# A change to a kernel

A Trainium2 kernel in Tile. Each change is traced through the code before it is run; then its result is given, and at the end why.

## The inputs

From the reference program:

~~~python
D_MODEL = 1024
BATCH = 1
SEQ = 1024
DEPTH = 1
CHUNK = 64
D_MIX = D_MODEL
GLA_W = D_MIX // 2
GLA_HEADS = 4
GLA_DV = GLA_W // GLA_HEADS
GLA_DK = GLA_DV // 2
GLA_QK_W = GLA_HEADS * GLA_DK
GLA_GATE_RANK = 16
GLA_GATE_TAU = 16.0
HGRN_W = D_MIX // 4
HGRN_HEADS = 4
HGRN_DV = HGRN_W // HGRN_HEADS
HGRN_DK = 64
HGRN_QK_W = HGRN_HEADS * HGRN_DK
SB_W = D_MIX - GLA_W - HGRN_W
SB_HEADS = 4
SB_DH = SB_W // SB_HEADS
SB_BLOCK = 128
IN_WIDTHS = (GLA_QK_W, GLA_QK_W, GLA_W, GLA_GATE_RANK, GLA_W,
             HGRN_QK_W, HGRN_QK_W, HGRN_W, HGRN_W,
             SB_W, SB_W, SB_W, SB_W)
D_IN = sum(IN_WIDTHS)
EPS = 1e-6
ATT_HEADS = 8
ATT_KV_HEADS = 2
ATT_HEAD_DIM = 64
ATT_GROUP = ATT_HEADS // ATT_KV_HEADS
WINDOW = 128
BLOCK = 128
ML_HEADS = 4
ML_HEAD_DIM = 128
ML_CHUNK = 64
CONV_WIDTH = 4
MEM_LEN = 256
X_HEADS = 4
X_HEAD_DIM = 128
N_GROUPS = 4
EXPERTS_PER_GROUP = 8
N_EXPERTS = N_GROUPS * EXPERTS_PER_GROUP
TOP_K = 2
D_EXPERT = 512
MOE_BLOCK = 128
def setup_inputs(seed=0):
    out = dict(first_inputs(seed))
    for name, value in second_inputs(seed + 1).items():
        if name != "x":
            out[name + "_2"] = value
    return out
def setup_inputs(seed=0):
    import zlib
    import numpy as np
    out = dict(_drawn_inputs(seed))
    spreads = {}
    factors = {'b_gla_gate': 3.055,
     'conv_b_2': 7.19,
     'norm_att_out_2': 3.36,
     'norm_ml_out_2': 3.345,
     'norm_cross_2': 8.0,
     'norm_mem_2': 8.0,
     'b_router_group_2': 30.904,
     'b_router_expert_2': 40.912,
     'norm_final_2': 7.913,
     'norm_ffn_2': 8.0}
    for name, (base, spread) in spreads.items():
        noise = np.random.default_rng([zlib.crc32(name.encode()), seed]).standard_normal(out[name].shape)
        drawn = base * np.exp(spread * noise) if base else spread * noise
        out[name] = __import__('jax').numpy.asarray(drawn.astype(out[name].dtype))
    for name, factor in factors.items():
        out[name] = (out[name] * factor).astype(out[name].dtype)
    return out
~~~

## The kernel

This version passes the check below. Parts that the changes do not touch are left out, as marked.

~~~python
import math
from contextlib import ExitStack
import concourse.bass as bass
import concourse.tile as tile
from concourse import mybir
from concourse._compat import with_exitstack
from concourse.masks import make_identity
F32 = mybir.dt.float32
F32R = mybir.dt.float32r
I32 = mybir.dt.int32
U8 = mybir.dt.uint8
BF16 = mybir.dt.bfloat16
# ... lines 13 to 17 left out
S = 1024
D = 1024
# ... lines 20 to 29 left out
):
    nc = tc.nc
    pe, act, dve, pool, sp = nc.tensor, nc.scalar, nc.vector, nc.gpsimd, nc.sync
    def A(o, i, f, **kw):
        act.activation(out=o, in_=i, func=f, **kw)
    def TT(o, a, b, op, eng=None):
        (eng or dve).tensor_tensor(out=o, in0=a, in1=b, op=op)
# ... lines 37 to 41 left out
    def STT(o, a, s, b, op0, op1, **kw):
        dve.scalar_tensor_tensor(out=o, in0=a, scalar=s, in1=b, op0=op0, op1=op1, **kw)
    MUL, ADD, SUB, MAX, MIN, POW = (
        ALU.mult, ALU.add, ALU.subtract, ALU.max, ALU.min, ALU.pow)
# ... lines 46 to 67 left out
    def vec_cols(v, n, eng=None):
        a = col(n)
        (eng or sp).dma_start(out=a, in_=v.rearrange("(k p) -> p k", p=128))
# ... lines 71 to 77 left out
    def split(hi, lo, src, scale=None):
# ... lines 79 to 84 left out
    def slab(parts, k, n):
        raw = wp.tile([128, 1024], F32, name="raw", tag="raw", bufs=2)
# ... lines 87 to 92 left out
        p_, s_ = (wp, 2) if len(wps) == 1 or n_w[0] % 3 < 2 else (wps[1], 1)
        n_w[0] += 1
        hi = p_.tile([128, 1024], F32R, name="whi", tag="whi", bufs=s_)
        lo = p_.tile([128, 1024], F32R, name="wlo", tag="wlo", bufs=s_)
# ... lines 97 to 111 left out
    def proj_fm(hT, parts, n=128, k=8):
# ... lines 113 to 117 left out
    def proj_tm(hT, w, c0, done, kk=8, n=256, bk=None):
# ... lines 119 to 122 left out
        def part(j, k0):
            o = os_[j]
            for k in range(k0, k0 + step):
                for a in range(2):
                    ts_ = slice((2 * j + a) * 128, (2 * j + a + 1) * 128)
                    hi, lo = ws[k // step]
# ... lines 129 to 162 left out
        A(r, ms, AF.Ln, bias=epsc[0:o.shape[0]])
        A(r, r, AF.Exp, scale=-0.5)
# ... lines 165 to 169 left out
        A(junk, xt, AF.Square, scale=float(n) ** -0.5, accum_out=ss)
# ... lines 171 to 173 left out
    def feat(srcs, scale=None, bias=None, n=HALF, ks=range(8)):
        out_ = []
        for k in ks:
# ... lines 177 to 179 left out
            hi, lo = fslice(n)
# ... lines 181 to 190 left out
    def mix2_rows(h):
        xr = load_rows(u_d, h)
        for t, xt in enumerate(xr):
# ... lines 194 to 197 left out
    def cross_rows(h):
        xr = load_rows(x2_d, h)
        for t, xt in enumerate(xr):
            TS(xt, xt, rms[:, 1, 4 * h + t:4 * h + t + 1], MUL)
        return xr
    def rows_of(h, t, n=1):
        return slice(h * HALF + t * 128, h * HALF + (t + n) * 128)
    def load_rows(src, h, n=4, tag="xt", bufs=4, p=None, after=None):
        xr = []
        for t in range(n):
            xt = (p or nx).tile([128, D], F32, name=tag, tag=tag, bufs=bufs)
# ... lines 209 to 214 left out
    def resid_out(h, yT, w, kk, src, dst, kind, mul=None, pre=None, wide=None):
        sq = st.tile([128, 4, 4], F32, name="sqs", tag="sqs", bufs=2)
        rest_ = []
        for n in range(4):
            cs_ = slice(n * 256, (n + 1) * 256)
# ... lines 220 to 283 left out
    A(cs, cs, AF.Ln, bias=1.0)
    A(cs, cs, AF.Exp, scale=-1.0)
# ... lines 286 to 290 left out
    G = 2
    wl_raw = wp.tile([128, 1024], F32, name="raw", tag="raw", bufs=2)[:, 0:128].rearrange("p (k n) -> p k n", k=8)
# ... lines 293 to 317 left out
    def ada_gate():
        for n in range(2):
# ... lines 320 to 323 left out
            for k0 in range(0, 8, 2):
                raw = wp.tile([128, 1024], F32, name="raw", tag="raw", bufs=2)
# ... lines 326 to 332 left out
    with ExitStack() as ad_stack:
# ... lines 334 to 336 left out
        for g in range(G):
            was.append([])
            for i in range(8):
                raw = adp.tile([128, 2, 1024 // G], F32, name="wa", tag="wa", bufs=8 * G)
# ... lines 341 to 353 left out
        for k in range(8):
# ... lines 355 to 371 left out
            hi, lo = fslice()
# ... lines 373 to 390 left out
        with tc.high_priority(offset=800):
# ... lines 392 to 396 left out
    def gla_levels(key, h, q, k, sp_, v, dv, cexp, write):
# ... lines 398 to 468 left out
        TT(d.rearrange("p (c t) -> p c t", t=128), P3, P3[:, :, 127:128].to_broadcast([128, 4, 128]), SUB, eng=pool)
        kd = a1.tile([128, HALF], F32, name="kd", tag="kp", bufs=2)
        A(kd, d, AF.Exp, scale=cexp)
        TT(kd, k, kd, MUL)
        qs = a1.tile([128, HALF], F32, name="qs", tag="E", bufs=3)
        A(qs, P, AF.Exp, scale=-cexp)
        TT(qs, q, qs, MUL)
        dec = a1.tile([128, 4], F32, name="dec", tag="dec", bufs=2)
        A(dec, P[:, 127::128], AF.Exp, scale=-cexp)
# ... lines 478 to 481 left out
        A(kt.rearrange("p c d -> p (c d)"), o, AF.Copy)
# ... lines 483 to 487 left out
        before = []
        for ch in range(4):
            s0 = states.get(key)
            before.append(s0)
# ... lines 492 to 497 left out
            else:
                STT(s1, s0, dec[:, ch:ch + 1], up[:, ch, 0:dv], MUL, ADD)
            states[key] = s1
        def last():
            ov = atb2()[:, :, 0:4 * dv].rearrange("p h (c n) -> p h c n", c=4)
            for ch in range(4):
                for hh in range(2):
                    r = slice(64 * hh, 64 * hh + 64)
# ... lines 506 to 512 left out
    def norm_out(y, ov, f0, dv, gated):
        ss = st.tile([128, 8], F32, name="ss8", tag="ss4", bufs=4)
        for hh in range(2):
            sq = st.tile([128, 512], F32, name="sq", tag="ft", bufs=2)
            A(sq[:, 0:4 * dv], ov[:, hh].rearrange("p c n -> p (c n)"), AF.Square, scale=float(dv) ** -0.5)
# ... lines 518 to 524 left out
        for hh in range(2):
            for ch in range(4):
                yv = y[:, ch, f0 + hh * dv:f0 + (hh + 1) * dv]
                STT(yv, ov[:, hh, ch], ss[:, 4 * hh + ch:4 * hh + ch + 1], yv, MUL, MUL)
    def silu(o, src, mul=False):
# ... lines 530 to 534 left out
        else:
            A(o, src, AF.Copy)
        A(ev, ev, AF.Exp)
        A(ev, ev, AF.Ln, bias=1.0)
        A(ev, ev, AF.Exp, scale=-1.0)
# ... lines 540 to 542 left out
    def memory_rows():
        nmm = vec_cols(norm_mem_2[0], 8)
        mr = load_rows(mem_2[0], 0, 2)
        for xt in mr:
            r = rstd_of(xt, D, junk_tile())
            TS(xt, xt, r, MUL)
        for k in range(8):
# ... lines 550 to 553 left out
            mT.append((t[:, 0], t[:, 1]))
    def memory_out(i, t):
        sp.dma_start(out=mem_d[i], in_=t.bitcast(F32))
# ... lines 557 to 567 left out
    def first_mixer(h, hT, ahead):
# ... lines 569 to 572 left out
        def values(c0):
            v = a1.tile([128, 4, 256], F32, name="vv", tag="vv", bufs=2)
            proj_tm(hT, w_in[0], c0, lambda i, b: A(v[:, 2 * i:2 * i + 2], b, AF.Copy))
# ... lines 576 to 594 left out
        A(lrs, lr[0:32], AF.Copy)
        sps = []
        for pr in range(2):
# ... lines 598 to 600 left out
            s_ = a1.tile([128, HALF], F32, name="sp", tag="sp", bufs=2)
# ... lines 602 to 604 left out
            STT(s_, g, nbg[:, pr:pr + 1], e, ADD, MAX)
            sps.append(s_)
        qc = a1.tile([128, 2, HALF], F32, name="qc", tag="qc", bufs=1)
        for j in range(2):
            fm(2576 + 128 * j, lambda b, j=j: A(qc[:, j], b, AF.Copy, scale=0.125))
            fm(2832 + 128 * j, lambda b, j=j: A(kc_full[:, j, h * HALF:(h + 1) * HALF], b, AF.Copy))
        proj_tm(hT, w_in[0], 3088, lambda i, b: A(vc_full[:, 4 * h + 2 * i:4 * h + 2 * i + 2], b, AF.Copy))
        y_sb = ytile()
        for t in range(4):
            with tc.high_priority(offset=0):
# ... lines 615 to 617 left out
                for pr in range(2):
                    carry = [None, None]
                    for s0 in range((n // 4) * 4, -1, -4):
                        ns = min(4, n + 1 - s0)
                        w = ns * 128
                        for hh in range(2):
                            r = slice(64 * hh, 64 * hh + 64)
# ... lines 625 to 629 left out
                            A(z[:, 0:w], zp[:, 0:w], AF.Copy)
                            if s0 + ns - 1 == n:
                                dg = slice(w - 128, w)
# ... lines 633 to 636 left out
                            TT(cu[:, 0:w], z[:, 0:w], e[:, 0:w], SUB, eng=pool)
# ... lines 638 to 646 left out
                            TT(z[:, 0:w], z[:, 0:w], cu[:, 0:w], SUB, eng=pool)
# ... lines 648 to 658 left out
                A(y_sb[:, t], os_[:, 0:256], AF.Copy)
        def qk(c0, c1):
            q = a1.tile([128, HALF], F32, name="q", tag="q", bufs=2)
            k = a1.tile([128, HALF], F32, name="k", tag="k", bufs=2)
            fm(c0, lambda b: A(q, b, AF.Copy, scale=0.125))
            fm(c1, lambda b: A(k, b, AF.Copy))
# ... lines 665 to 679 left out
        def qk_b(pr):
# ... lines 681 to 683 left out
            s_ = a1.tile([128, HALF], F32, name="sp", tag="sp", bufs=2)
            def forget(b):
                e = a1.tile([128, HALF], F32, name="spe", tag="E", bufs=3)
                d = a1.tile([128, HALF], F32, name="spx", tag="d", bufs=2)
                A(k, b, AF.Copy)
                TS(e, b, -1.0, MUL, 40.0, MIN)
                A(e, e, AF.Exp)
                A(d, e, AF.Ln, scale=lb[:, pr:pr + 1], bias=1.0)
                A(e, e, AF.Ln, bias=1.0)
                STT(s_, k, -1.0, e, MUL, MAX)
                STT(k, k, -1.0, s_, MUL, SUB)
# ... lines 695 to 728 left out
    def second_rows():
        xt = load_rows(x[0], 1)
        for x_ in xt:
            r = rstd_of(x_, D, junk_tile())
            TS(x_, x_, r, MUL)
        return xt
    yT = first_mixer(0, hT0, early(second_rows, scale=scc, bias=shc))
    sp.dma_start(out=fnw, in_=final_norm_w.partition_broadcast(128))
    for a_, v_ in ((nmx, norm_mix_2), (ncr, norm_cross_2)):
        sp.dma_start(out=a_, in_=v_[0].rearrange("(k p) -> p k", p=128))
# ... lines 739 to 741 left out
    yT = first_mixer(1, hT, early(lambda: mix2_rows(0), scale=nmx))
# ... lines 743 to 749 left out
    wps.append(mkpool("wp2", wp2_stack))
    x3_d = tc.dram_tile([S, D], F32)
# ... lines 752 to 754 left out
    sp.dma_start(out=nco[:, 0:4], in_=norm_att_out_2[0].rearrange("(k p) -> p k", p=128))
    sp.dma_start(out=nco[:, 4:8], in_=norm_ml_out_2[0].rearrange("(k p) -> p k", p=128))
    cvb = vec_cols(conv_b_2[0], 8)
    cvw = a2.tile([128, 4, 8], F32, name="cvw")
    for j in range(4):
        sp.dma_start(out=cvw[:, j], in_=conv_w_2[0, j].rearrange("(k p) -> p k", p=128))
    bgt = col(1)
    pool.memset(bgt, 0.0)
    sp.dma_start(out=bgt[0:4], in_=b_gates_2[0, 0:4].rearrange("(p o) -> p o", o=1))
    sp.dma_start(out=bgt[32:36], in_=b_gates_2[0, 4:8].rearrange("(p o) -> p o", o=1))
    sinks = col(8)
    sp.dma_start(out=sinks, in_=att_sinks_2[0].partition_broadcast(128))
    wg = a2.tile([128, 8, 64], F32R, name="wg")
    wgl = a2.tile([128, 8, 64], F32R, name="wgl")
    wg_raw = wp.tile([128, 1024], F32, name="raw", tag="raw", bufs=2)[:, 0:512].rearrange("p (k n) -> p k n", k=8)
    pool.memset(wg_raw, 0.0)
    sp.dma_start(out=wg_raw[:, :, 0:4], in_=kview(w_in_2[0])[:, :, 2816:2820])
    sp.dma_start(out=wg_raw[:, :, 32:36], in_=kview(w_in_2[0])[:, :, 2820:2824])
# ... lines 773 to 791 left out
    def first_norm(h):
        def pre(xp, t, cs_):
            for a in range(2):
                STT(xp[:, a], xp[:, a], rms[:, 0, 4 * h + t + a:4 * h + t + a + 1], fnw[:, cs_], MUL, MUL)
        return pre
    pools = {}
    def mt(shape, name, tag, bufs, dt=F32):
        return pools["mix"].tile(shape, dt, name=name, tag=tag, bufs=bufs)
    def mlstm(h, hT, y, yT, ahead):
# ... lines 801 to 813 left out
        A(e, e, AF.Ln, bias=1.0)
# ... lines 815 to 823 left out
        for nm, r_ in (("B", B), ("A", Ar)):
            rowc[nm] = a2.tile([4, 1], F32, name="rc" + nm, tag="rc" + nm, bufs=2)
            pool.tensor_copy(out=rowc[nm], in_=r_[:, HALF - 1:HALF])
# ... lines 827 to 834 left out
        A(ct, o[:, 0:256].rearrange("p (c n) -> p c n", c=4), AF.Copy)
        v = mt([128, 4, 4, 129], "mv", "mv", 1)
        pool.memset(v[:, :, :, 128:129], 1.0)
        for j in range(2):
            proj_tm(hT, w_in_2[0], 1792 + 256 * j,
                    lambda i, b, j=j: [A(v[:, 2 * i + t, 2 * j:2 * j + 2, 0:128], b[:, t].rearrange(
                        "p (h n) -> p h n", h=2), AF.Copy) for t in range(2)])
# ... lines 842 to 847 left out
        def conv(f, dst):
            b = proj_fm(hT, [win[:, :, 768 + 128 * f:768 + 128 * f + 128]])
            raw = mt([128, HALF + 3], "cr", "cr", 2)
            pool.tensor_copy(out=raw[:, 0:3], in_=hist[:, f])
            A(raw[:, 3:], b, AF.Copy)
            pool.tensor_copy(out=hist[:, f], in_=raw[:, HALF:HALF + 3])
            acc = mt([128, HALF], "ca", "ca", 2)
            A(acc, raw[:, 0:HALF], AF.Identity, scale=cvw[:, 0, f:f + 1], bias=cvb[:, f:f + 1])
            for j in range(1, 4):
                STT(acc, raw[:, j:j + HALF], cvw[:, j, f:f + 1], acc, MUL, ADD)
            e_ = mt([128, HALF], "ce", "ce", 1)
            TS(e_, acc, -1.0, MUL, 40.0, MIN, eng=pool)
            A(e_, e_, AF.Exp)
            A(e_, e_, AF.Ln, bias=1.0)
            A(e_, e_, AF.Exp, scale=-1.0)
            TT(dst, acc, e_, MUL, eng=pool)
        def step_a(hd, q, k):
# ... lines 865 to 871 left out
            for ch in range(4):
                cs_ = slice(ch * 128, (ch + 1) * 128)
                A(dt[:, ch], bc[:, cs_], AF.Exp, scale=-1.0, bias=acol[:, ch:ch + 1])
                A(qf[:, cs_], bc[:, cs_], AF.Exp, scale=-1.0, bias=aend[:, hd, ch:ch + 1])
# ... lines 876 to 883 left out
            for ch in range(4):
                cs_ = slice(ch * 128, (ch + 1) * 128)
                pe.matmul(out=sc[:, cs_], lhsT=k[:, cs_], rhs=q[:, cs_], start=True, stop=True)
            p_ = mt([128, 4, 128], "mp", "mp", 2)
            TT(p_, sc.rearrange("p (c t) -> p c t", c=4), dt, MUL)
# ... lines 889 to 892 left out
            return p_, kt, qf, wk
        def step_b(hd, p_, kt, qf, wk):
# ... lines 895 to 899 left out
            for ch in range(4):
                u = up[ch // 2][:, (ch % 2) * 129:(ch % 2) * 129 + 129]
                s0 = ml_state[hd]
                before.append(s0)
# ... lines 904 to 906 left out
                else:
                    STT(s1, s0, wk[:, 4 + ch:5 + ch], u, MUL, ADD)
                ml_state[hd] = s1
            for a in range(2):
                ov = bank("ml", 2)
                for ch in (2 * a, 2 * a + 1):
                    cs_ = slice(ch * 128, (ch + 1) * 128)
                    o = ov[:, (ch % 2) * 129:(ch % 2) * 129 + 129]
                    s0 = before[ch]
                    pe.matmul(out=o, lhsT=p_[:, ch], rhs=v[:, ch, hd], start=True, stop=s0 is None)
                    if s0 is not None:
                        pe.matmul(out=o, lhsT=qf[:, cs_], rhs=s0, start=False, stop=True)
# ... lines 919 to 927 left out
        def ogate(i, b, j):
# ... lines 929 to 932 left out
            A(e_, e_, AF.Exp, scale=-1.0)
            yv = y[:, 2 * i:2 * i + 2, 512 + 256 * j:768 + 256 * j]
            TT(yv, yv, e_, MUL)
        def step_d(hd):
            hs = slice(512 + hd * 128, 512 + hd * 128 + 128)
            sq = st.tile([128, 4, 128], F32, name="sq", tag="ft", bufs=2)
            A(sq, y[:, :, hs], AF.Square, scale=float(128) ** -0.5)
# ... lines 940 to 962 left out
    def window(h, hT, y, yT):
        win = kview(w_in_2[0])
        hs = slice(h * HALF, (h + 1) * HALF)
        q = mt([128, 4, HALF], "wq", "wq", 1)
        for j in range(4):
            A(q[:, j], proj_fm(hT, [win[:, :, 64 * j:64 * j + 64], win[:, :, 256 + 64 * j:256 + 64 * j + 64]]),
              AF.Copy, scale=0.125)
        A(k_full[:, hs], proj_fm(hT, [win[:, :, 512:640]]), AF.Copy)
        vt = mt([128, HALF], "vt", "ca", 2)
        A(vt, proj_fm(hT, [win[:, :, 640:768]]), AF.Copy)
# ... lines 973 to 975 left out
        for t in range(4):
# ... lines 977 to 980 left out
            lg = mt([128, 8, 256], "lg", "lg", 1)
            mx = mt([128, 8], "mx", "mx", 2)
            for j in range(0, 4, 2):
                sc = [bank("sc", 2) for _ in range(2)]
                for g in range(2):
                    for jj in range(2):
                        r = slice(64 * g, 64 * g + 64)
                        pe.matmul(out=sc[g][:, jj * 256:jj * 256 + w], lhsT=q[r, j + jj, t * 128:(t + 1) * 128],
                                  rhs=k_full[r, k0:k0 + w], start=True, stop=True)
                for g in range(2):
                    for jj in range(2):
                        hd = g * 4 + j + jj
                        STT(lg[:, hd, 0:w], ndist[:, first:256], 2.0 ** -(hd + 1), sc[g][:, jj * 256:jj * 256 + w],
                            MUL, ADD)
            dve.reduce_max(out=mx, in_=lg[:, :, 0:w], axis=AX.X)
# ... lines 996 to 1001 left out
            for hd in range(8):
                A(lg[:, hd, 0:w], lg[:, hd, 0:w], AF.Exp, bias=mx[:, hd:hd + 1], accum_out=sm[:, hd:hd + 1])
# ... lines 1004 to 1007 left out
            for hd in range(0, 8, 2):
                tp = tpb()
                transpose4(tp, [lg[:, hd + i // nk, (i % nk) * 128:(i % nk) * 128 + 128] for i in range(2 * nk)])
# ... lines 1011 to 1032 left out
    def memory():
        for i, shape in enumerate(([128, 4, 256], [128, 2, 512])):
            for j, nm in enumerate("hl"):
                t = xp_.tile(shape, F32R, name="kv"[i] + nm)
                mem_kv["kv"[i] + nm] = t
                for p in range(2):
                    v = t[:, 2 * p:2 * p + 2] if i == 0 else t[:, :, 256 * p:256 * p + 256]
                    sp.dma_start(out=v.bitcast(F32), in_=mem_d[2 * i + p, :, j])
    def cross_q(hT, hds=range(4)):
        qT = []
        wv = kview(w_cq_2[0])
        for hd in hds:
            b = proj_fm(hT, [wv[:, :, hd * 128:(hd + 1) * 128]])
            t = xp_.tile([128, 2, HALF], F32R, name="cq", tag="cq", bufs=8)
            qT.append((t[:, 0], t[:, 1]))
            split(*qT[-1], b, KS)
        return qT
    def cross_att(h, qT, between=lambda hd: None):
        kTh, kTl, cvh, cvl = (mem_kv[n_] for n_ in ("kh", "kl", "vh", "vl"))
        oT = []
        for hd in range(4):
            pt = xp_.tile([128, 2, 2, HALF], F32R, name="pth", tag="pth", bufs=2)
            for tt in range(2):
                scv = bank("sc", 2).rearrange("p (b n) -> p b n", b=2)
                for i in range(2):
                    ts_ = slice((2 * tt + i) * 128, (2 * tt + i + 1) * 128)
# ... lines 1059 to 1063 left out
                p_ = xp_.tile([128, 2, 256], F32, name="cp", tag="cp", bufs=2)
                for i in range(2):
                    A(p_[:, i], scv[:, i], AF.Exp, bias=mx[:, i:i + 1], accum_out=sm[:, i:i + 1])
                dve.reciprocal(out=sm, in_=sm)
                TT(p_, p_, sm[:, :, None].to_broadcast([128, 2, 256]), MUL, eng=dve)
                tp = tpb()
                transpose4(tp, [p_[:, i % 2, (i // 2) * 128:(i // 2) * 128 + 128] for i in range(4)])
                ts_ = slice(tt * 256, (tt + 1) * 256)
# ... lines 1072 to 1074 left out
            for s_ in range(2):
                v_ = slice(hd * 128, (hd + 1) * 128)
                mm3(o, (cvh[:, s_, v_], cvl[:, s_, v_]), (pt[:, 0, s_], pt[:, 1, s_]), s_ == 0, s_ == 1)
            t_ = xp_.tile([128, 2, HALF], F32R, name="cq", tag="cq", bufs=8) if h == 0 else \
                nx.tile([128, 2, HALF], F32R, name="co", tag="xt", bufs=4)
            oT.append((t_[:, 0], t_[:, 1]))
            split(*oT[-1], o)
        return oT
    def cross_out(h, oT):
        wr, brow = wr_["w"]
        nff = wr_["n"]
        xr = load_rows(x2_d, h, tag="xr", bufs=8, p=cr, after=xr_after[h] if h == 0 else None)
        sq = st.tile([128, 4, 4], F32, name="sqs", tag="sqs", bufs=2)
        lg = bank("ml", 2)
        pend = []
        for n in range(4):
            cs_ = slice(n * 256, (n + 1) * 256)
            def add(j, b, n=n, cs_=cs_):
                for t in range(2):
                    TT(xr[2 * j + t][:, cs_], b[:, t], xr[2 * j + t][:, cs_], ADD)
                for t in range(2):
                    A(junk_tile()[:, 0:256], xr[2 * j + t][:, cs_], AF.Square, scale=float(D) ** -0.5,
# ... lines 1097 to 1109 stand in the diff
                              start=(n == 0 and j == 0 and i == 0), stop=(n == 3 and j == 1 and i == 3))
            if h == 0:
                proj_tm(oT, w_co_2[0], n * 256, add, kk=4)
            else:
                proj_tm(oT, w_co_2[0], n * 256, add, kk=4, bk=(mmb, lambda: bank("sc", 2))[n % 2])()
        pend.pop()()
# ... lines 1116 to 1126 stand in the diff
    y_d = tc.dram_tile([2 * S, D], F32)
    wr_ = {}
    def router_weights():
        wr = cr.tile([128, 8, 36], F32, name="wr")
        sp.dma_start(out=wr[:, :, 0:4], in_=kview(w_router_group_2[0]))
        sp.dma_start(out=wr[:, :, 4:36], in_=kview(w_router_expert_2[0]))
        brow = cr.tile([128, 36], F32, name="brow")
        sp.dma_start(out=brow[:, 0:4], in_=b_router_group_2[0].partition_broadcast(128))
        sp.dma_start(out=brow[:, 4:36], in_=b_router_expert_2[0].partition_broadcast(128))
        nffc = cr.tile([128, 8], F32, name="nffc")
        sp.dma_start(out=nffc, in_=norm_ffn_2[0].rearrange("(k p) -> p k", p=128))
        TT(wr, wr, nffc[:, :, None].to_broadcast([128, 8, 36]), MUL)
        wr_["w"] = (wr, brow)
        nff = nx.tile([128, D], F32, name="nff", tag="fnw")
        sp.dma_start(out=nff, in_=norm_ffn_2[0].partition_broadcast(128))
        wr_["n"] = nff
    mix_stack = ExitStack()
    pools["mix"] = mkpool("mix", mix_stack)
    for h in range(2):
        y = mt([128, 4, D], "y2", "y2", 1)
        yT = [None] * 8
        window(h, hT, y, yT)
        mlstm(h, hT, y, yT, early(lambda: mix2_rows(1), scale=nmx) if h == 0 else
              early(lambda: cross_rows(0), scale=ncr))
# ... lines 1151 to 1163 left out
    o0 = cross_att(0, q0, lambda hd: q1.extend(cross_q(hT, [hd])))
# ... lines 1165 to 1172 left out
    NE, C = 32, 128
    er2 = mkpool("er2")
    mo2 = mkpool("mo2")
    rr = mo2.tile([128, 16, 2 * NE], F32R, name="rr")
    rt = mkpool("rt")
    mo = mkpool("mo")
    idt = mo.tile([128, NE, 2], I32, name="idt")
    posk = mo.tile([128, 16], F32, name="posk")
    pk = mo.tile([128, 2, 8], F32, name="pk")
# ... lines 1182 to 1185 left out
    ew = mkpool("ew")
    er = mkpool("er")
    def route():
# ... lines 1189 to 1192 left out
        on = tl([128, 128], "on", F32R)
# ... lines 1194 to 1206 left out
        eb = tl([128, NE], "eb")
        pool.iota(eb, pattern=[[1024, NE]], base=0, channel_multiplier=0, allow_small_or_imprecise_dtypes=True)
# ... lines 1209 to 1221 left out
        g, e = lgt[:, :, 0:4], lgt[:, :, 4:36].rearrange("p t (g j) -> p t g j", g=4)
# ... lines 1223 to 1228 left out
        STT(ein, o1, -1e30, ein, MUL, ADD)
        m2, o2 = first_max(ein, 8, "2")
        oh = []
        for i, o_ in enumerate((o1, o2)):
            t_ = tl([128, 8, 4, 8], f"oh{i}")
            TT(t_, goh[:, :, :, None].to_broadcast([128, 8, 4, 8]), o_[:, :, None, :].to_broadcast([128, 8, 4, 8]), MUL)
            oh.append(t_.rearrange("p t g j -> p t (g j)"))
            rv = rr[:, i * 8:i * 8 + 8].rearrange("p t (e k) -> p t e k", k=2)
            for kk, src in enumerate((rows_[:, 0], rows_[:, 1 + i])):
                TT(rv[:, :, :, kk], oh[i], src[:, :, None].to_broadcast([128, 8, NE]), MUL, eng=pool)
        both = tl([128, 8, NE], "both", F32R)
# ... lines 1240 to 1243 left out
        for s_ in range(1, 8):
            pe.matmul(out=pp[:, s_ * NE:256], lhsT=on, rhs=both[:, 0:8 - s_].rearrange("p t e -> p (t e)"),
                      start=False, stop=(s_ == 7))
        pin = [tl([128, 8, NE], f"pin{i}") for i in range(2)]
# ... lines 1248 to 1260 left out
        r1 = tl([128, 8], "r1")
        TS(r1, d, 1.0, ADD)
        dve.reciprocal(out=r1, in_=r1)
        TT(pk[:, 0], r1, gw, MUL)
        TT(pk[:, 1], pk[:, 0], d, MUL)
        cnt = tl([128, NE], "cnt", F32R)
        dve.reduce_sum(out=cnt.bitcast(F32), in_=both.bitcast(F32).rearrange("p t e -> p e t"), axis=AX.X)
        pc = bank("gu", 4)
# ... lines 1269 to 1274 stand in the diff
        for i in range(2):
            TT(pin[i], oh[i], eb[:, None, :].to_broadcast([128, 8, NE]), MUL)
            dve.reduce_sum(out=posk[:, i * 8:i * 8 + 8], in_=pin[i], axis=AX.X)
        TT(posk, posk, pos0, ADD)
    pos0 = mo.tile([128, 16], F32, name="pos0")
    twos = mo.tile([128, 1], F32, name="twos")
    pool.memset(twos, 2.0 * S)
    def table(pos, rhs, n, out_i):
        o = bank("gu", 4)
        for i in range(2):
            m = ew.tile([128, 8, 128], F32R, name="mt_", tag="ys", bufs=2)
            TT(m, islot[:, None].to_broadcast([128, 8, 128]),
               pos[:, 8 * i:8 * i + 8, None].to_broadcast([128, 8, 128]), ALU.is_equal)
            for j in range(8):
                pe.matmul(out=o[:, 0:n], lhsT=m[:, j], rhs=rhs(8 * i + j), start=(i + j == 0), stop=(i + j == 8))
# ... lines 1290 to 1296 stand in the diff
        raw = rings[nm][0].tile([128, 2048], F32, name=nm, tag=nm, bufs=rings[nm][1])
        sp.dma_start(out=raw, in_=src)
        return raw
    def esplit(raw, n=2048):
        hi = ew.tile([128, 2048], F32R, name="ehi", tag="ehi", bufs=HB)
        lo = ew.tile([128, 2048], F32R, name="elo", tag="elo", bufs=HB)
        A(hi, raw, AF.Copy)
        if n < 2048:
            TT(lo[:, n:], raw[:, n:], hi[:, n:].bitcast(F32), SUB, eng=pool)
        TT(lo[:, 0:n], raw[:, 0:n], hi[:, 0:n].bitcast(F32), SUB)
        return hi, lo
    def gather(xe, itok):
        pool.indirect_dma_start(out=xe, out_offset=None, in_=xn_d[:, :],
                                in_offset=bass.IndirectOffsetOnAxis(ap=itok, axis=0),
                                bounds_check=S - 1, oob_is_err=False)
    def x_tile():
        return [mo2.tile([128, 8, 128], F32R, name=n_, tag=n_, bufs=2) for n_ in ("xh", "xl")]
# ... lines 1314 to 1317 left out
    def up_half(o, xs, w, half, mid=None):
        for i in range(4):
            k = 4 * half + i
            mm3(o, (xs[0][:, k], xs[1][:, k]), [p_[:, i * 512:(i + 1) * 512] for p_ in w], k == 0, k == 7)
# ... lines 1322 to 1329 left out
    def down_half(yo, hs, w, half):
        for i in range(2):
            k = 2 * half + i
            for n in range(2):
                c0 = i * 1024 + n * 512
                mm3(yo[:, n], (hs[0][:, k], hs[1][:, k]), [p_[:, c0:c0 + 512] for p_ in w], k == 0, k == 3)
    def scatter(yo, irow):
        ys = ew.tile([128, D], F32, name="ys", tag="ys", bufs=2)
        A(ys, yo.rearrange("p a n -> p (a n)"), AF.Copy)
        put(ys, irow)
    def put(ys, irow):
        pool.indirect_dma_start(out=y_d[:, :], out_offset=bass.IndirectOffsetOnAxis(ap=irow, axis=0),
                                in_=ys, in_offset=None, bounds_check=2 * S - 1, oob_is_err=False)
    units = []
    for e in range(NE + 1):
        new = [(nm, e, half) for nm in "gu" for half in range(2)] if e < NE else []
        old = [("d", e - 1, half) for half in range(2)] if e else []
        units += new[0:1] + old + new[1:] if e == NE - 1 else new + old
    ring_of, at, last_in, n_in = [], [], {}, {}
    for i in range(len(units)):
        nm = wide[i % len(wide)] if i < WIDE else "eraw"
        slot = (nm, n_in.get(nm, 0) % rings[nm][1])
        n_in[nm] = n_in.get(nm, 0) + 1
        ring_of.append(nm)
        at.append(last_in.get(slot, -1))
        last_in[slot] = i
    w_src = {"g": w_e_gate_2, "u": w_e_up_2, "d": w_e_down_2}
    raws = {}
    def load_unit(i):
        nm, e, half = units[i]
        raws[i] = eload(w_src[nm][e, half], ring_of[i])
    for i in range(len(wide)):
        if ring_of[i] == "eraw2":
            load_unit(i)
    route_ = route()
    next(route_)
    xes = [ew.tile([128, D], F32, name=f"xe{i}") for i in range(2)]
    for t_ in xes:
        pool.memset(t_, 0.0)
    with tc.high_priority(offset=200):
        table(pos0, lambda j: rr[:, j], 2 * NE, idt.rearrange("p e k -> p (e k)"))
    next(route_, None)
# ... lines 1372 to 1382 stand in the diff
    TS(d_, posk.rearrange("p (i t) -> p i t", i=2), -1024.0 * (NE - 1), ADD)
    g_ = mo.tile([128, 2, 8], F32, name="g_")
    TS(g_, d_, 0.0, ALU.is_ge)
    TT(g_, g_, pk, MUL)
    TT(g_[:, 0], g_[:, 0], g_[:, 1], ADD)
    TT(d_[:, 0], d_[:, 0], d_[:, 1], MAX)
    lm = ew.tile([128, 8, 128], F32, name="lm", tag="ys", bufs=2)
    TT(lm, islot[:, None].to_broadcast([128, 8, 128]), d_[:, 0, :, None].to_broadcast([128, 8, 128]), ALU.is_equal)
    for g in range(2):
        tp = bank("tpe", 2)
        transpose4(tp, [lm[:, 4 * g + i] for i in range(4)])
        A(onehot[:, 4 * g:4 * g + 4], tp.rearrange("p (k n) -> p k n", k=4), AF.Copy)
    o = bank("gu", 4)
    for t in range(8):
        pe.matmul(out=o[:, 0:1], lhsT=lm[:, t], rhs=g_[:, 0, t:t + 1], start=(t == 0), stop=(t == 7))
    dve.tensor_copy(out=last_w, in_=o[:, 0:1])
    def lsplit(src):
        raw = ew.tile([128, 2048], F32, name="lraw", tag="elo", bufs=HB)
        sp.dma_start(out=raw, in_=src)
        hi = ew.tile([128, 2048], F32R, name="lhi", tag="ehi", bufs=HB)
# ... lines 1403 to 1408 stand in the diff
        rounds = nc.values_load(rounds_t[0:1, 0:1], min_val=0, max_val=7)
    with tc.For_i(0, rounds) as r_:
        with tc.For_i(0, NE) as e_:
            pos = ew.tile([128, 16], F32, name="pos", tag="pos", bufs=1)
            TS(pos, posk, shift, SUB)
            ti = ew.tile([128, 2], I32, name="ti", tag="ti", bufs=1)
            table(pos, lambda j: tkr[:, j], 2, ti)
            lx = ew.tile([128, D], F32, name="lx", tag="ys", bufs=2)
            pool.memset(lx, 0.0)
            gather(lx, ti[:, 0:1])
# ... lines 1419 to 1422 left out
            for w in (w_e_gate_2, w_e_up_2):
                o = bank("gu", 4)
                for half in range(2):
                    up_half(o, xs, lsplit(w[bass.ds(e_, 1), half].rearrange("o p n -> (o p) n")), half)
                gu.append(o)
            hb = ew.tile([128, 512], F32, name="hb", tag="hb", bufs=2)
            A(hb, gu[0], AF.Silu)
            TT(hb, hb, gu[1], MUL)
            tp = bank("tpe", 2)
            h_part(tp, hb)
            hs = h_tile()
            split(*hs, tp.rearrange("p (k n) -> p k n", k=4))
            yo = y_bank()
            for half in range(2):
                down_half(yo, hs, lsplit(w_e_down_2[bass.ds(e_, 1), half].rearrange("o p n -> (o p) n")), half)
            scatter(yo, ti[:, 1:2])
# ... lines 1439 to 1455 stand in the diff
        TT(dg, ident[:, None].to_broadcast([128, 8, 128]), pk[:, 1, :, None].to_broadcast([128, 8, 128]), MUL, eng=pool)
# ... lines 1457 to 1472 stand in the diff
        for n in range(2):
            cs_ = slice(n * 512, n * 512 + 512)
            o = bank("gu", 4)
            pe.matmul(out=o, lhsT=dg[:, t], rhs=yt[:, D + n * 512:D + n * 512 + 512], start=True, stop=False)
            for i, p_ in enumerate(ys):
                pe.matmul(out=o, lhsT=onehot[:, t], rhs=p_[:, cs_], start=False, stop=(i == 1 and t not in ON_PE))
            if t in ON_PE:
# ... lines 1480 to 1487 stand in the diff
            A(xt, xt, AF.Copy, scale=r)
            TT(xt, xt, nfw_[0], MUL, eng=pool)
        else:
            STT(xt, xt, r, nfw_[0], MUL, MUL)
        sp.dma_start(out=out[0, t * 128:(t + 1) * 128, :], in_=xt)
    with tc.manual_schedule():
        xss[0] = x_tile()
# ... lines 1495 to 1501 stand in the diff
                split_unit(i + AHEAD)
            w = parts.pop(i)
            if nm in "gu":
                if half == 0:
                    banks[nm, e] = bank("gu", 4)
                if (nm, half) == ("g", 0) and e:
                    def mid():
                        tps[e - 1] = bank("tpe", 2)
                        h_part(tps[e - 1], hbs.pop(e - 1))
                else:
                    mid = None
                up_half(banks[nm, e], xss[e], w, half, mid)
                if (nm, half) == ("g", 0) and e:
                    hss[e - 1] = h_tile()
                    split(*hss[e - 1], tps.pop(e - 1).rearrange("p (k n) -> p k n", k=4))
                if (nm, half) == ("g", 1):
                    hbs[e] = ew.tile([128, 512], F32, name="hb", tag="hb", bufs=2)
                    A(hbs[e], banks.pop(("g", e)), AF.Silu)
                if nm == "u":
                    if half:
                        TT(hbs[e], hbs[e], banks.pop(("u", e)), MUL)
                    if e + 1 < NE:
                        if half == 0:
                            xss[e + 1] = x_tile()
                        x_part(xes[(e + 1) % 2], xss[e + 1], half)
                        if half and e + 3 < NE:
                            gather(xes[(e + 1) % 2], idt[:, e + 3, 0:1])
            else:
                if e == NE - 1 and half == 0:
                    tp = bank("tpe", 2)
                    h_part(tp, hbs.pop(e))
                    hss[e] = h_tile()
                    split(*hss[e], tp.rearrange("p (k n) -> p k n", k=4))
                if half == 0:
                    yos[e] = y_bank()
                down_half(yos[e], hss[e], w, half)
# ... lines 1538 to 1548 stand in the diff
        TT(dg0, ident[:, None].to_broadcast([128, len(ON_PE), 128]),
           pk[:, 0, ON_PE[0]:ON_PE[-1] + 1, None].to_broadcast([128, len(ON_PE), 128]), MUL, eng=pool)
# ... lines 1551 to 1556 stand in the diff
                if t_ < 2:
                    first_sum(3 + t_)
            rsq(ssf[:, t:t + 2], ssf[:, t:t + 2], 2)
            if t:
                last_norm(t - 2)
                last_norm(t - 1)
        last_norm(6)
        last_norm(7)
_INS = ['x', 'c', 'w_ada', 'b_ada', 'w_in', 'w_gla_gate2', 'b_gla_gate', 'gla_norm_w', 'hgrn_lb_logits',
# ... lines 1566 to 1570 left out
def kernel(**inputs):
# ... lines 1572 to 1578 left out
    for name in _INS:
# ... lines 1580 to 1585 left out
        args.append(nc.dram_tensor(f"in_{name}_dram", a.shape, _mybir.dt.from_np(a.dtype), kind="ExternalInput").ap())
    for i, (shape, dtype) in enumerate(_OUTS):
        dt = _mybir.dt.from_np(_np.dtype(dtype))
        args.append(nc.dram_tensor(f"out_{i}_dram", shape, dt, kind="ExternalOutput").ap())
# ... lines 1590 to 1593 left out
~~~

## The check

Each version is built for the chip and then run in the instruction-level simulator with its race detector on. The run must end, and the outputs must be finite and agree with the reference within bounds. A version can fail by a data race, a semaphore race, a deadlock, NaN or inf, wrong values, a read of memory that it has not written, or a refusal by the build. The simulator fills memory that was never written with NaN and refuses most reads of bytes that still belong to an earlier tile. Tile gives a tile its slot at its first write; tiles of one tag take their slots in the order in which the code first writes them, while other ready work may be reordered; a deadlock over slots is found when the kernel is built.

## Change 1, to the kernel above

~~~diff
--- before.py
+++ after.py
@@ -1097,13 +1097,19 @@
                       accum_out=sq[:, 2 * j + t, n:n + 1])
                 if pend:
                     pend.pop()()
-                pend.append(lambda: logits(j, n))
-            def logits(j, n):
+                pend.append(lambda: logits(j, n, cs_))
+            def logits(j, n, cs_):
                 tp = tpb() if h == 0 else bank("sc", 2)
                 transpose4(tp, [xr[2 * j + i // 2][:, (2 * n + i % 2) * 128:(2 * n + i % 2 + 1) * 128]
                                 for i in range(4)])
                 xT = nx.tile([128, 512], F32, name="xT", tag="xp", bufs=XPB)
                 A(xT, tp, AF.Copy)
+                if n > 1:
+                    c_ = slice(0, 768) if n == 2 else cs_
+                    for t in range(2 * j, 2 * j + 2):
+                        act.dma_start(out=x3_d[rows_of(h, t), c_], in_=xr[t][:, c_])
+                    for t in range(2 * j, 2 * j + 2):
+                        TT(xr[t][:, c_], xr[t][:, c_], nff[:, c_], MUL, eng=pool)
                 for i in range(4):
                     t = 2 * j + i // 2
                     pe.matmul(out=lg[:, t * 36:t * 36 + 36], lhsT=xT[:, i * 128:(i + 1) * 128], rhs=wr[:, 2 * n + i % 2],
@@ -1116,11 +1122,11 @@
         r = st.tile([128, 4], F32, name="ssr", tag="ss4", bufs=4)
         dve.reduce_sum(out=r, in_=sq, axis=AX.X)
         rsq(r, r, 4)
-        for t in range(4):
-            STT(lgt[:, 4 * h + t], lg[:, t * 36:t * 36 + 36], r[:, t:t + 1], brow, MUL, ADD)
+        with tc.high_priority():
+            for t in range(4):
+                STT(lgt[:, 4 * h + t], lg[:, t * 36:t * 36 + 36], r[:, t:t + 1], brow, MUL, ADD)
         for t, xt in enumerate(xr):
-            act.dma_start(out=x3_d[rows_of(h, t), :], in_=xt)
-            STT(xt, xt, r[:, t:t + 1], nff, MUL, MUL)
+            A(xt, xt, AF.Copy, scale=r[:, t:t + 1])
             act.dma_start(out=xn_d[rows_of(h, t), :], in_=xt)
     lgt = const.tile([128, 8, 36], F32, name="lgt")
     xn_d = tc.dram_tile([S, D], F32)
@@ -1269,6 +1275,7 @@
         pe.matmul(out=pc[:, 0:NE], lhsT=on.bitcast(F32), rhs=cnt.bitcast(F32), start=True, stop=True)
         mc = tl([128, 1], "mc")
         dve.reduce_max(out=mc, in_=pc[:, 0:NE], axis=AX.X)
+        STT(mc, idt[:, 0, 0:1], 0.0, mc, MUL, ADD)
         TS(mc, mc, -1.0, ADD)
         dve.tensor_copy(out=rounds_t, in_=mc)
         TS(rounds_t, rounds_t, 7, ALU.arith_shift_right)
@@ -1290,7 +1297,7 @@
         A(out_i, o[:, 0:n], AF.Identity, scale=-1.0, bias=twos)
     RAWB, RAWB2 = 6, 5
     HB = 3
-    WIDE = 150
+    WIDE = 187
     rings = {"eraw": (er, RAWB), "eraw2": (er2, RAWB2)}
     wide = ["eraw"] * RAWB + ["eraw2"] * RAWB2
     def eload(src, nm="eraw"):
@@ -1372,11 +1379,9 @@
     for i in range(len(wide)):
         if i not in raws:
             load_unit(i)
-    for e in range(2):
-        gather(xes[e], idt[:, e, 0:1])
-    zt = ew.tile([128, D], F32, name="zt", tag="ys", bufs=2)
-    pool.memset(zt, 0.0)
-    put(zt, idt[:, NE - 1, 1:2])
+    with tc.high_priority(offset=200):
+        for e in range(2):
+            gather(xes[e], idt[:, e, 0:1])
     onehot = mo.tile([128, 8, 128], F32R, name="onehot")
     last_w = mo.tile([128, 1], F32, name="last_w")
     d_ = mo.tile([128, 2, 8], F32, name="d_")
@@ -1403,6 +1408,8 @@
         lo = ew.tile([128, 2048], F32R, name="llo", tag="elo", bufs=HB)
         split(hi, lo, raw)
         return hi, lo
+    parts, raws0 = {}, raws.pop(0)
+    parts[0] = esplit(raws0)
     shift = mo.tile([128, 1], F32, name="shift")
     pool.memset(shift, float(C))
     with tc.tile_critical():
@@ -1439,17 +1446,18 @@
             TS(shift, shift, 1024.0, ADD)
         TS(shift, shift, float(C - NE * 1024), ADD)
     AHEAD = HB - 1
-    parts, banks, hbs, hss, tps, xss, yos = {}, {}, {}, {}, {}, {}, {}
+    banks, hbs, hss, tps, xss, yos = {}, {}, {}, {}, {}, {}
     def split_unit(i):
         nm, e, half = units[i]
         parts[i] = esplit(raws.pop(i), 1024 if (nm, half) in (("u", 1), ("d", 1)) else 2048)
     x3t, yts, nfw_ = [], [], []
-    def rest_of_stream():
-        for i in range(4):
-            xt = er2.tile([128, 2048], F32, name="x3t", tag="eraw2", bufs=RAWB2)
-            sp.dma_start(out=xt.rearrange("p (a n) -> p a n", a=2),
-                         in_=x3_d[i * 256:(i + 1) * 256, :].rearrange("(a p) n -> p a n", p=128))
-            x3t.extend((xt[:, 0:D], xt[:, D:]))
+    ZERO_AT = 5
+    def rest_of_stream(i):
+        xt = er2.tile([128, 2048], F32, name="x3t", tag="eraw2", bufs=RAWB2)
+        sp.dma_start(out=xt.rearrange("p (a n) -> p a n", a=2),
+                     in_=x3_d[i * 256:(i + 1) * 256, :].rearrange("(a p) n -> p a n", p=128))
+        x3t.extend((xt[:, 0:D], xt[:, D:]))
+    def norm_and_weights():
         t = er2.tile([128, 2048], F32, name="nfw", tag="eraw2", bufs=RAWB2)
         sp.dma_start(out=t[:, 0:D], in_=norm_final_2.partition_broadcast(128))
         dg = t[:, D:].rearrange("p (t n) -> p t n", t=8)
@@ -1457,16 +1465,17 @@
         nfw_.extend((t[:, 0:D], dg))
     def row_of_y():
         t = len(yts)
-        yt = er.tile([128, 2 * D], F32, name="fy", tag="eraw", bufs=RAWB)
+        yt = er.tile([128, 2 * D], F32, name="fy", tag="eraw", bufs=RAWB) if t < RAWB else \
+            ew.tile([128, 2 * D], F32, name="fy2", tag="e" + ("hi", "lo")[t - RAWB], bufs=HB)
         sp.dma_start(out=yt, in_=y_d.rearrange("(t k) d -> t (k d)", k=2)[t * 128:(t + 1) * 128, :])
         yts.append(yt)
     def rows_of_y():
         for _ in range(RAWB):
             row_of_y()
     ssf = mo.tile([128, 8], F32, name="ssf")
-    ON_PE = (5, 6, 7)
+    ON_PE, ON_POOL = (7,), (5, 6)
     def first_sum(t):
-        if t not in ON_PE:
+        if t not in ON_PE + ON_POOL:
             STT(x3t[t], yts[t][:, 0:D], pk[:, 0, t:t + 1], x3t[t], MUL, ADD)
     def last_sum(t, ys):
         xt, yt, dg = x3t[t], yts[t], nfw_[1]
@@ -1480,8 +1489,6 @@
                 pe.matmul(out=o, lhsT=dg0[:, ON_PE.index(t)], rhs=yt[:, cs_], start=False, stop=True)
             TT(xt[:, cs_], xt[:, cs_], o, ADD)
         A(junk_tile(), xt, AF.Square, scale=float(D) ** -0.5, accum_out=ssf[:, t:t + 1])
-        if len(yts) < 8:
-            row_of_y()
     def last_norm(t):
         xt, r = x3t[t], ssf[:, t:t + 1]
         if t in (1, 3):
@@ -1495,7 +1502,7 @@
         x_part(xes[0], xss[0], 0)
         x_part(xes[0], xss[0], 1)
         gather(xes[0], idt[:, 2, 0:1])
-        for i in range(AHEAD):
+        for i in range(1, AHEAD):
             split_unit(i)
         for i, (nm, e, half) in enumerate(units):
             if i + AHEAD < len(units):
@@ -1538,11 +1545,20 @@
                 if half and e < NE - 1:
                     scatter(yos.pop(e), idt[:, e, 1:2])
                     if e == NE - 2:
-                        rest_of_stream()
                         rows_of_y()
             for k in range(len(units)):
                 if at[k] == i:
                     load_unit(k)
+            if i - len(units) + 12 in range(4):
+                rest_of_stream(i - len(units) + 12)
+            if i == len(units) - 8:
+                norm_and_weights()
+            if (nm, e, half) == ("u", ZERO_AT, 0):
+                zt = ew.tile([128, D], F32, name="zt", tag="ys", bufs=2)
+                pool.memset(zt, 0.0)
+                put(zt, idt[:, NE - 1, 1:2])
+        row_of_y()
+        row_of_y()
         ys = [ew.tile([128, 2048], F32R, name="e" + p_, tag="e" + p_, bufs=HB)[:, 0:D] for p_ in ("hi", "lo")]
         yo = yos.pop(NE - 1).rearrange("p a n -> p (a n)")
         dg0 = ew.tile([128, len(ON_PE), 128], F32, name="dg0", tag="hb", bufs=2)
@@ -1551,6 +1567,9 @@
         for t in range(3):
             first_sum(t)
         split(*ys, yo, last_w)
+        for t in ON_POOL:
+            A(yts[t][:, 0:D], yts[t][:, 0:D], AF.Copy, scale=pk[:, 0, t:t + 1])
+            TT(x3t[t], x3t[t], yts[t][:, 0:D], ADD, eng=pool)
         for t in range(0, 8, 2):
             for t_ in (t, t + 1):
                 last_sum(t_, ys)
~~~

### Trace

1. The hunks in order.
- H1, `cross_out`: `logits` takes `cs_`; for n > 1 it stores `xr` columns to `x3_d` on the ACT queue and multiplies them by `nff` on GpSimd.
- H2: the `lgt` writes get high priority; the tail becomes an ACT scale by `r` and the `xn_d` store.
- H3, `route`: new `STT` reads `idt[:, 0, 0:1]`, writes `mc`.
- H4: `WIDE` 150 to 187; alters `ring_of` and `at`, tags eraw (6 slots) and eraw2 (5 slots).
- H5: first gathers get high priority; the `zt` scatter is removed.
- H6: `parts[0] = esplit(raws0)` is placed before the `For_i` loops; tags ehi, elo (HB = 3).
- H7: `rest_of_stream(i)` and `norm_and_weights` are separated; tag eraw2.
- H8: `row_of_y` uses ehi and elo for t = 6, 7; `ON_PE = (7,)`, `ON_POOL = (5, 6)`.
- H9: `row_of_y` leaves `last_sum`.
- H10: the prologue splits `range(1, AHEAD)`.
- H11: new call places for H7, `zt` at ("u", 5, 0) in tag ys, two `row_of_y()` after the loop.
- H12: the `ON_POOL` sums on ACT and GpSimd.

2. H1. Is a column scaled before its transpose or store? Each `add(j)` pops the previous `logits`, so the order is add(0,n), logits(1,n-1), add(1,n), logits(0,n). logits(j,2) transposes columns 512:768 of tiles 2j, 2j+1, then stores and scales 0:768. Columns 0:512 were added, squared and transposed at n = 0, 1; columns 512:768 were squared in add(j,2). logits(j,3) gets `cs_` = 768:1024, bound by the default `cs_=cs_` of `add`; the last one runs at `pend.pop()()`. Every column is stored once, then scaled once. The store reads `xr` before the GpSimd write in trace order, a dependency on one tile that Tile orders. `xr` and `nff` are SBUF, legal for GpSimd.

3. H2. Before: xt·r·nff. After: (xt·nff)·r with `r[:, t:t + 1]` as a per-partition scale. Only rounding differs.

4. H3. Who writes `idt` before this read? `next(route_)` runs the first part, `table(pos0, ..., idt...)` writes all of `idt`, and `next(route_, None)` runs the rest. The `yield` line is left out. `pos0` and `rr` must exist before `table`, and `TT(posk, posk, pos0, ADD)` closes the second part. The read adds 0·idt, an int32 converted to fp32, so `mc` keeps its value if `idt` is written. The in0 is int32 in SBUF, in1 fp32 in SBUF, both from partition 0; the Trainium skill, "VectorE: DVE Perf Modes", states that integer operands are converted to fp32. Whether the builder takes mixed dtypes here is not printed.

5. H4. Units: e = 0 gives 4, e = 1..31 give 6 each, e = 32 gives 2: 192. For i < 187, i mod 11 in 0..5 is eraw, 6..10 is eraw2; 187 = 17·11. The last eraw2 units are 182..186. Units 187..191 are eraw with n_in 102..106, slots 0..4, `at` = 176..180. Order at the end: 178–181 new(30), 182–183 d29, 184 g31h0, 185–186 d30, 187 g31h1, 188–189 u31, 190–191 d31. Unit k is split at iteration k−2, and its successor is loaded at the end of iteration k, after that split.

6. H7 and H11, eraw2. `i - 192 + 12 in range(4)` gives i = 180..183; `norm_and_weights` runs at 184. Units 182..186 are split at iterations 180..184, each at the top of the iteration. So each of the five new tiles follows the split that frees a slot: 182 at 180, up to 186 at 184. Five tiles hold five slots to the end, and no later eraw2 tile exists. `x3_d` was complete after `cross_out`.

7. H8, eraw. `rows_of_y` runs at i = 186 and asks six slots. Units 187 and 188 are split by 186; 189, 190, 191 are split at 187, 188, 189; unit 181 left one slot free. Three `fy` loads therefore wait on the SP queue for later splits. Those splits need only raws whose loads were traced at 178..180 and ehi/elo slots freed by matmuls; no unit load follows 180, and the scatters go on the GpSimd queue. The passing version placed `rows_of_y` here too, with 189..191 also eraw; the trace shows no cycle.

8. Are the `y_d` rows written before `rows_of_y`? Scatters for e = 0..30 precede it, the last at i = 186. The zero scatter for expert 31 is now at ("u", 5, 0), i = 4 + 6·4 + 2 = 30, long before. It now follows the `For_i` loops; those write overflow rows, while `idt[:, 31, 1:2]` names first-round rows, so the rows are disjoint. Unused slots carry index 2·S and are dropped by `bounds_check`. `zt` takes a ys slot between the scatters of e = 3 and e = 4; both release on their DMA.

9. H8 and H11, ehi and elo after the loop. `fy2` is 2048 fp32, the size of the tag. With three slots: units 190 and 191 hold two, 189 is released after its matmuls. `fy2` (t = 6 ehi, t = 7 elo) takes that slot; `ys` takes the slot of 190 after `down_half`. Two tiles per tag live to the end, within three. Their `y_d` reads follow all scatters.

10. H6 and H10. `parts[0]` holds one ehi and one elo slot across the loops. `lsplit` allocates `lraw` (elo), `lhi` (ehi), `llo` (elo): two elo slots at once, and 3 − 1 = 2 remain. First call: raw and lo fill both; raw frees after `split`. Second call: raw takes that slot; lo waits for the first lo, freed by `up_half` matmuls that need only the first pair. Every later call repeats this, and the back edge drains. ehi has two free slots for one tile. The count is exact but sufficient. `raws.pop(0)` was loaded by the `range(len(wide))` loop; unit 0 is ("g", 0, 0), n = 2048 as in `split_unit`. The prologue splits unit 1, iteration 0 splits unit 2 and pops `parts[0]`: three slots.

11. H12 and H9. first_sum covers 0..2 directly and 3, 4 through `first_sum(3 + t_)`; tiles 5, 6 get pk0·y on ACT and an SBUF add on GpSimd; tile 7 goes through `dg0[:, 0]`, built from `pk[:, 0, 7:8]`. `stop` flags follow `t not in ON_PE`. All eight `yts` exist before `last_sum`, so the removed call leaves no gap. `last_sum` reads `yt[:, D:]` for t = 5, 6, untouched by the in-place scale.

12. Weighing. No printed line leads to a fault. The riskiest places are the elo count inside the loops, closed by `HB = 3` against one held tile and two live ones, and the `idt` read, closed by `table(pos0, ...)` standing before `next(route_, None)`. A slot deadlock or a refusal of the int32 operand stays possible. The forecast is a pass.

Verdict before the run: it passes the check (chance of passing: 66 in 100).

### Result

The version deadlocked.

~~~text
DeadlockException: Deadlock detected!
Tile eraw_15355 (needed by I-15356, InstDMACopy from kernel.py::1305) is waiting for a slot of tag 'eraw' (without tag= or offset=, a tile's tag is its name) of pool 'er' (bufs=6); all of that tag's slots are held by eraw_15020, eraw_15022, eraw_15024, eraw_15026, eraw_15028, eraw_15334.
Tile lraw_15162 (needed by I-15091, BassTileLoopBlock from kernel.py::1417) is waiting for a slot of tag 'elo' of pool 'ew' (bufs=3); only 1 of that tag's slots is held (by elo_15070), but this control-flow block can't start until as many are free as its body uses.
If the tiles on a line above must be live at the same time, raise bufs= for their tag or give some of them another tag.
  line 1609, in kernel: with _tile.TileContext(nc, schedule_with_timeline_sim=True) as tc:
~~~

## Trying a fix

`parts[0] = esplit(raws0)`, added before the loops, takes one `ehi` and one `elo` slot until iteration 0 multiplies with them. The message's `lraw` line says that the loop block cannot start until as many `elo` slots are free as its body uses, with `elo_15070` holding one of three. The body's six `lsplit` calls put `lraw` and `llo` in that tag, so its use is evidently the full three; counting two live tiles is not enough. The `eraw` line is the consequence: later splits stand behind the block, so no raw is released. `lhi` meets the same limit in `ehi`. With the body and its three slots per tag left as they are, the repair must leave both tags empty at the block. Splitting unit 0 in the prologue does this; a separate pair of tiles would cost 16 KiB per partition.

~~~diff
--- before.py
+++ after.py
@@ -1409,6 +1409,5 @@
         split(hi, lo, raw)
         return hi, lo
-    parts, raws0 = {}, raws.pop(0)
-    parts[0] = esplit(raws0)
+    parts = {}
     shift = mo.tile([128, 1], F32, name="shift")
     pool.memset(shift, float(C))
@@ -1503,5 +1502,5 @@
         x_part(xes[0], xss[0], 1)
         gather(xes[0], idt[:, 2, 0:1])
-        for i in range(1, AHEAD):
+        for i in range(AHEAD):
             split_unit(i)
         for i, (nm, e, half) in enumerate(units):
~~~

With no weight pair alive across the loops, all three slots of `ehi` and `elo` are free for the body, as in the passing version. The prologue then splits units 0 and 1, and iteration 0 splits unit 2: three slots again. No space is added. The remaining risk is a fault at the end of the stream that the deadlock hid, in the new `eraw2`, `fy2` or `ON_POOL` lines; their slot counts close, so a pass is likely. Chance of passing: 84 in 100.

The patched version passed the check.

The run confirms that with no `esplit` pair held across the loops the version builds and passes; it does not test the `ehi` tag separately, and the patched version was not run on a chip. The patch cures the fault, and gives up only the early split of unit 0. "so no raw is released" goes too far: the early split had read unit 0's raw, so that slot could be released. Both tags are mended.

## Why change 1 failed

The rule comes from the message: a control-flow block starts only when as many slots of a tag are free as its body uses. A tile that is made before the block and still needed once the block is to start cannot free its slot in time. Before the change, no `esplit` preceded the loops; the first ones stood in the prologue, after them, so the body found the whole ring free.

On a chip. The build stops while the instructions are being ordered, so no program exists and nothing reaches a chip.

The trace in hindsight. Step 10 reached the right lines and closed them wrongly: "two elo slots at once, and 3 − 1 = 2 remain" and "The count is exact but sufficient." It assumed without checking that a `For_i` body takes slots one tile at a time, as unrolled code does, so that the peak of live tiles decides. The printed code showed the exposure: 12 tiles made in `elo` inside the body on a three-slot tag, and `parts[0]` newly holding one slot until the `up_half` matmuls that follow `w = parts.pop(i)`. Its remark "ehi has two free slots for one tile" rests on the same assumption: six `lhi` tiles share `ehi` with the held `hi`, though the message does not name that tag. Step 12 repeated the closure. The index in step 8, i = 4 + 6·4 + 2 = 30, holds.

To carry over. When a change makes a tile before a `For_i` or other control-flow block and the tile is still needed once the block is to start, check whether its tag is also used inside the body. The block starts only when as many slots are free as its body uses, so the fewest slots with which the body could get by is not the count to compare.
